# Scaling of the turned projection groups is split into token halves inside the next unit's low-part loop, with the retention gate's SiLU and product moved later

A Trainium2 kernel in raw Bass, reviewed for correctness before it was run.

## The reference

~~~python
import math
import jax, jax.numpy as jnp
from jax import lax
import numpy as np
D_MODEL = 2048
BATCH = 1
SEQ = 256
DEPTH = 2
N_DIFF_HEADS = 4
DIFF_HEAD_DIM = 128
DIFF_V_DIM = 2 * DIFF_HEAD_DIM
N_DIFF_MAPS = 2 * N_DIFF_HEADS
Q_BLOCK = 128
N_RET_HEADS = 4
RET_KEY_DIM = 256
RET_V_DIM = 256
RET_CHUNK = 128
ROPE_BASE = 10000.0
NUM_BUCKETS = 32
MAX_DISTANCE = 128
POOL_WINDOWS = (2, 4, 8, 16)
N_POOL_GROUPS = 4
POOL_GROUP_DIM = D_MODEL // N_POOL_GROUPS
D_FF = 5632
CONV_WIDTH = 3
EPS = 1e-6
NEG_INF = -1e30
DIFF_QK_WIDTH = N_DIFF_HEADS * 2 * DIFF_HEAD_DIM
DIFF_V_WIDTH = N_DIFF_HEADS * DIFF_V_DIM
RET_QK_WIDTH = N_RET_HEADS * RET_KEY_DIM
RET_V_WIDTH = N_RET_HEADS * RET_V_DIM
IN_SPLITS = (DIFF_QK_WIDTH, DIFF_QK_WIDTH, DIFF_V_WIDTH,
             RET_QK_WIDTH, RET_QK_WIDTH, RET_V_WIDTH, RET_V_WIDTH)
IN_WIDTH = sum(IN_SPLITS)
MIX_WIDTH = DIFF_V_WIDTH + RET_V_WIDTH
N_PAR_LAYERS = (DEPTH + 1) // 2
N_POOL_LAYERS = DEPTH // 2
kernel_name = "hybrid_diffattn_retention_pool_convffn"
def rms_norm(x, g):
    xf = x.astype(jnp.float32)
    y = xf * lax.rsqrt(jnp.mean(xf * xf, axis=-1, keepdims=True) + EPS)
    return (y * g.astype(jnp.float32)).astype(x.dtype)
def t5_bucket(dist):
    max_exact = NUM_BUCKETS // 2
    is_small = dist < max_exact
    df = jnp.maximum(dist, 1).astype(jnp.float32)
    large = max_exact + (jnp.log(df / max_exact) / math.log(MAX_DISTANCE / max_exact)
                         * (NUM_BUCKETS - max_exact)).astype(jnp.int32)
    large = jnp.minimum(large, NUM_BUCKETS - 1)
    return jnp.where(is_small, dist, large)
def diff_attention(q, k, v, rel_bias, lam, subln, lam_init):
    B, S, _ = q.shape
    H, M, dh = N_DIFF_HEADS, N_DIFF_MAPS, DIFF_HEAD_DIM
    q = q.reshape(B, S, M, dh).transpose(0, 2, 1, 3).astype(jnp.float32) * (dh ** -0.5)
    k = k.reshape(B, S, M, dh).transpose(0, 2, 1, 3).astype(jnp.float32)
    v = v.reshape(B, S, H, DIFF_V_DIM).transpose(0, 2, 1, 3).astype(jnp.float32)
    n_blk = S // Q_BLOCK
    q_blocks = jnp.moveaxis(q.reshape(B, M, n_blk, Q_BLOCK, dh), 2, 0)
    k_pos = jnp.arange(S)
    def block(args):
        blk, qb = args
        q_pos = blk * Q_BLOCK + jnp.arange(Q_BLOCK)
        dist = q_pos[:, None] - k_pos[None, :]
        bias = rel_bias[t5_bucket(jnp.maximum(dist, 0))]
        s = jnp.einsum('bmqd,bmkd->bmqk', qb, k) + jnp.moveaxis(bias, -1, 0).astype(jnp.float32)
        s = jnp.where(dist[None, None] >= 0, s, NEG_INF)
        p = jax.nn.softmax(s, axis=-1).reshape(B, H, 2, Q_BLOCK, S)
        a = p[:, :, 0] - lam * p[:, :, 1]
        return jnp.einsum('bhqk,bhkd->bhqd', a, v)
    o = lax.map(block, (jnp.arange(n_blk), q_blocks))
    o = jnp.moveaxis(o, 0, 2).reshape(B, H, S, DIFF_V_DIM).transpose(0, 2, 1, 3)
    o = rms_norm(o, subln) * (1.0 - lam_init)
    return o.reshape(B, S, DIFF_V_WIDTH)
def rotary(t, cos, sin):
    half = t.shape[-1] // 2
    t1, t2 = t[..., :half], t[..., half:]
    return jnp.concatenate([t1 * cos - t2 * sin, t1 * sin + t2 * cos], axis=-1)
def retention(q, k, v, g):
    B, S, _ = q.shape
    H, DK, DV, C = N_RET_HEADS, RET_KEY_DIM, RET_V_DIM, RET_CHUNK
    q = q.reshape(B, S, H, DK).transpose(0, 2, 1, 3).astype(jnp.float32)
    k = k.reshape(B, S, H, DK).transpose(0, 2, 1, 3).astype(jnp.float32)
    v = v.reshape(B, S, H, DV).transpose(0, 2, 1, 3).astype(jnp.float32)
    pos = jnp.arange(S, dtype=jnp.float32)
    inv_freq = 1.0 / (ROPE_BASE ** jnp.linspace(0.0, 1.0, DK // 2, dtype=jnp.float32))
    ang = pos[:, None] * inv_freq[None, :]
    cos, sin = jnp.cos(ang), jnp.sin(ang)
    q = rotary(q, cos, sin)
    k = rotary(k, cos, sin) * (DK ** -0.5)
    log_g = jnp.log(1.0 - 2.0 ** (-5.0 - jnp.arange(H, dtype=jnp.float32)))
    idx = jnp.arange(C, dtype=jnp.float32)
    rel = idx[:, None] - idx[None, :]
    inner_decay = jnp.where(rel[None] >= 0,
                            jnp.exp(jnp.maximum(rel, 0.0)[None] * log_g[:, None, None]), 0.0)
    q_decay = jnp.exp((idx + 1.0)[None, :] * log_g[:, None])[..., None]
    k_decay = jnp.exp((C - 1.0 - idx)[None, :] * log_g[:, None])[..., None]
    chunk_decay = jnp.exp(C * log_g)[:, None, None]
    n_chunk = S // C
    def to_chunks(t):
        return jnp.moveaxis(t.reshape(B, H, n_chunk, C, t.shape[-1]), 2, 0)
    def step(state, qkv):
        qc, kc, vc = qkv
        scores = jnp.einsum('bhid,bhjd->bhij', qc, kc) * inner_decay
        out = (jnp.einsum('bhij,bhje->bhie', scores, vc)
               + jnp.einsum('bhid,bhde->bhie', qc * q_decay, state))
        state = state * chunk_decay + jnp.einsum('bhjd,bhje->bhde', kc * k_decay, vc)
        return state, out
    state0 = jnp.zeros((B, H, DK, DV), jnp.float32)
    _, o = lax.scan(step, state0, (to_chunks(q), to_chunks(k), to_chunks(v)))
    o = jnp.moveaxis(o, 0, 2).reshape(B, H, S, DV)
    o = o * lax.rsqrt(jnp.mean(o * o, axis=-1, keepdims=True) + EPS)
    o = o.transpose(0, 2, 1, 3).reshape(B, S, RET_V_WIDTH)
    return o * jax.nn.silu(g.astype(jnp.float32))
def parallel_mixer(h, w_in, w_out, rel_bias, lq1, lk1, lq2, lk2, subln, layer_idx):
    proj = jnp.einsum('bsd,de->bse', h, w_in)
    offs = np.cumsum(IN_SPLITS)[:-1].tolist()
    aq, ak, av, rq, rk, rv, rg = jnp.split(proj, offs, axis=-1)
    lam_init = 0.8 - 0.6 * math.exp(-0.3 * layer_idx)
    lam = (jnp.exp(jnp.sum(lq1.astype(jnp.float32) * lk1.astype(jnp.float32)))
           - jnp.exp(jnp.sum(lq2.astype(jnp.float32) * lk2.astype(jnp.float32))) + lam_init)
    a_out = diff_attention(aq, ak, av, rel_bias, lam, subln, lam_init)
    r_out = retention(rq, rk, rv, rg)
    mixed = jnp.concatenate([a_out, r_out], axis=-1).astype(h.dtype)
    return jnp.einsum('bse,ed->bsd', mixed, w_out)
def pool_mixer(h, w_pool, scale):
    B, S, D = h.shape
    hg = h.astype(jnp.float32).reshape(B, S, N_POOL_GROUPS, POOL_GROUP_DIM)
    cs = jnp.cumsum(hg, axis=1)
    t = jnp.arange(1, S + 1, dtype=jnp.float32)
    groups = []
    for gi, w in enumerate(POOL_WINDOWS):
        c = cs[:, :, gi]
        lagged = jnp.pad(c, ((0, 0), (w, 0), (0, 0)))[:, :S]
        count = jnp.minimum(t, float(w))[None, :, None]
        groups.append((c - lagged) / count - hg[:, :, gi])
    pooled = jnp.stack(groups, axis=2).astype(h.dtype)
    y = jnp.einsum('bsgc,gce->bsge', pooled, w_pool).reshape(B, S, D)
    return y * scale
def conv_ffn(h, w_up, conv_w, conv_b, w_down):
    u = jnp.einsum('bsd,df->bsf', h, w_up)
    S = u.shape[1]
    y = conv_b
    for tap in range(CONV_WIDTH):
        shifted = jnp.pad(u, ((0, 0), (tap, 0), (0, 0)))[:, :S]
        y = y + shifted * conv_w[CONV_WIDTH - 1 - tap]
    val, gate = jnp.split(y, 2, axis=-1)
    return jnp.einsum('bsf,fd->bsd', jax.nn.silu(gate) * val, w_down)
def setup_inputs(seed: int = 0) -> dict:
    key = jax.random.key(seed)
    ks = jax.random.split(key, 20)
    f32 = jnp.float32
    nrm = lambda k, shape, s: jax.random.normal(k, shape, f32) * s
    return {
        "x": nrm(ks[0], (BATCH, SEQ, D_MODEL), 1.0),
        "rel_bias": nrm(ks[1], (NUM_BUCKETS, N_DIFF_MAPS), 0.5),
        "mix_norm": 1.0 + nrm(ks[2], (DEPTH, D_MODEL), 0.02),
        "ffn_norm": 1.0 + nrm(ks[3], (DEPTH, D_MODEL), 0.02),
        "final_norm": 1.0 + nrm(ks[4], (D_MODEL,), 0.02),
        "w_in": nrm(ks[5], (N_PAR_LAYERS, D_MODEL, IN_WIDTH), D_MODEL ** -0.5),
        "w_out": nrm(ks[6], (N_PAR_LAYERS, MIX_WIDTH, D_MODEL), MIX_WIDTH ** -0.5),
        "lam_q1": nrm(ks[7], (N_PAR_LAYERS, DIFF_HEAD_DIM), 0.1),
        "lam_k1": nrm(ks[8], (N_PAR_LAYERS, DIFF_HEAD_DIM), 0.1),
        "lam_q2": nrm(ks[9], (N_PAR_LAYERS, DIFF_HEAD_DIM), 0.1),
        "lam_k2": nrm(ks[10], (N_PAR_LAYERS, DIFF_HEAD_DIM), 0.1),
        "diff_subln": 1.0 + nrm(ks[11], (N_PAR_LAYERS, DIFF_V_DIM), 0.02),
        "pool_w": nrm(ks[12], (N_POOL_LAYERS, N_POOL_GROUPS, POOL_GROUP_DIM, POOL_GROUP_DIM), POOL_GROUP_DIM ** -0.5),
        "pool_scale": 1.0 + nrm(ks[13], (N_POOL_LAYERS, D_MODEL), 0.02),
        "w_up": nrm(ks[14], (DEPTH, D_MODEL, 2 * D_FF), D_MODEL ** -0.5),
        "conv_w": nrm(ks[15], (DEPTH, CONV_WIDTH, 2 * D_FF), CONV_WIDTH ** -0.5),
        "conv_b": nrm(ks[16], (DEPTH, 2 * D_FF), 0.01),
        "w_down": nrm(ks[17], (DEPTH, D_FF, D_MODEL), D_FF ** -0.5),
    }
def reference(x, rel_bias, mix_norm, ffn_norm, final_norm, w_in, w_out, lam_q1, lam_k1,
              lam_q2, lam_k2, diff_subln, pool_w, pool_scale, w_up, conv_w, conv_b, w_down):
    for l in range(DEPTH):
        h = rms_norm(x, mix_norm[l])
        if l % 2 == 0:
            i = l // 2
            x = x + parallel_mixer(h, w_in[i], w_out[i], rel_bias, lam_q1[i], lam_k1[i],
                                   lam_q2[i], lam_k2[i], diff_subln[i], l).astype(x.dtype)
        else:
            j = l // 2
            x = x + pool_mixer(h, pool_w[j], pool_scale[j]).astype(x.dtype)
        h = rms_norm(x, ffn_norm[l])
        x = x + conv_ffn(h, w_up[l], conv_w[l], conv_b[l], w_down[l]).astype(x.dtype)
    return rms_norm(x, final_norm)
_drawn_inputs = setup_inputs
def setup_inputs(seed=0):
    import zlib
    import numpy as np
    out = dict(_drawn_inputs(seed))
    spreads = {}
    factors = {'ffn_norm': 3.319,
     'final_norm': 2.865,
     'lam_k1': 3.146,
     'lam_q2': 3.07,
     'diff_subln': 5.341,
     'pool_scale': 4.934,
     'conv_b': 6.905}
    for name, (base, spread) in spreads.items():
        noise = np.random.default_rng([zlib.crc32(name.encode()), seed]).standard_normal(out[name].shape)
        drawn = base * np.exp(spread * noise) if base else spread * noise
        out[name] = __import__('jax').numpy.asarray(drawn.astype(out[name].dtype))
    for name, factor in factors.items():
        out[name] = (out[name] * factor).astype(out[name].dtype)
    return out
~~~

## The kernel before

This version passed the check below.

Parts that the change does not touch are left out, as marked.

~~~python
import math
from contextlib import ExitStack
import concourse.bass as bass
from concourse import mybir
ALU = mybir.AluOpType
ACT = mybir.ActivationFunctionType
AX = mybir.AxisListType
F32 = mybir.dt.float32
F32R = mybir.dt.float32r
P = 128
EPS = 1e-6
LAM_INIT = 0.8 - 0.6 * math.exp(-0.3 * 0)
POOL_WINDOWS = (2, 4, 8, 16)
RAW_SLOTS = 4
KT = 4
def trunk_kernel(nc, xT, rel_bias, norm_g, w_in, w_out, lam, subln, pool_w, pool_scale,
                 w_up, conv, w_down, bucket_onehot, rot_cos, rot_sin, decay, pool_matrix, ident_in, flip_in, outT):
    D, S = xT.shape
    DT = D // P
    DEPTH = w_up.shape[0]
    FF = w_down.shape[1]
    FT = FF // P
    COLS = KT * P
    PAIRS = FF // COLS
    DN_UNITS = FF // COLS
    DN_GROUPS = D // COLS
    UP_UNITS = D // COLS
    BD = rel_bias.shape[1]
    NB = rel_bias.shape[0]
    SPAN = bucket_onehot.shape[1]
    QK_SCALE = float(P) ** -0.5
    HEAD_V = 256
    GROUPS = [(0, "n"), (1024, "q"), (2048, "t"), (512, "q"), (1536, "q"), (2560, "t"),
              (3072, "q"), (4096, "q"), (5120, "t"), (3584, "q"), (4608, "q"), (5632, "t"),
              (6144, "q"), (6656, "f")]
    NG_IN = len(GROUPS)
    HALF = COLS // 2
    ACCS = [(G, 2 * half, 4 * G + 2 * half, 2) for G, (_, kind) in enumerate(GROUPS) if kind == "f" for half in range(2)]
    ACCS += [(G, 0, 4 * G, 4) for G, (_, kind) in enumerate(GROUPS) if kind != "f"]
    ACCS.sort()
    ACC_AT = {a[2]: i for i, a in enumerate(ACCS)}
    ACC_END = {a[2] + a[3] - 1: i for i, a in enumerate(ACCS)}
    ACC_OUT = [sum(2 if GROUPS[a[0]][1] in "nq" else 1 for a in ACCS[:i + 1]) for i in range(len(ACCS))]
    QUAD_GROUPS = [G for G, (_, kind) in enumerate(GROUPS) if kind == "q"]
    U_IN = 0
    U_OUT = U_IN + NG_IN * 4
    U_UP = [U_OUT + 16, 0]
    U_DN = [U_UP[0] + 8 * PAIRS, 0]
    U_POOL = U_DN[0] + DN_UNITS * DN_GROUPS
    U_UP[1] = U_POOL + 4
    U_DN[1] = U_UP[1] + 8 * PAIRS
    G_OUT = ACC_OUT[-1]
    G_UP = [G_OUT + 4, 0]
    G_DN = [G_UP[0] + 2 * PAIRS, 0]
    G_POOL = G_DN[0] + DN_GROUPS
    G_UP[1] = G_POOL + 4
    G_DN[1] = G_UP[1] + 2 * PAIRS
    DN_USES = [(DN_UNITS - s + RAW_SLOTS - 1) // RAW_SLOTS for s in range(RAW_SLOTS)]
    R_IN = [0] * 4
    R_OUT = [NG_IN] * 4
    R_UP = [[n + 4 for n in R_OUT], None]
    R_DN = [[n + 2 * PAIRS for n in R_UP[0]], None]
    R_POOL = [n + DN_GROUPS * m for n, m in zip(R_DN[0], DN_USES)]
    R_UP[1] = [n + 1 for n in R_POOL]
    R_DN[1] = [n + 2 * PAIRS for n in R_UP[1]]
    H_BASE = [0, DT, 2 * DT, 3 * DT]
    NORM_COLS = [slice(0, S + 2), slice(0, S), slice(S, S + 2), slice(0, S), slice(0, S)]
    SQ_GROUPS = [4, 4, 3, 4, 3]
    SQ_ADDS = [5, 5, 7, 5, 4]
    SQ_BASE = [sum(SQ_ADDS[:n]) for n in range(6)]
    POOL_BANKS = [4, 6, 0, 2]
    ATTN_START = (12, 15, 24, 27)
    RET_START = (39, 42, 47, 49)
    bounce = nc.dram_tensor("turned_rows", (P, 4 * S), F32, kind="Internal").ap()
    scratch = nc.dram_tensor("bias_strip", (BD, SPAN), F32, kind="Internal").ap()
    TURN = 32
    NEAR = [P + w for w in POOL_WINDOWS]
    ctx = ExitStack()
    with ctx:
        mixer = ExitStack()
        def sb(name, shape, dt=F32, stack=ctx):
            return stack.enter_context(nc.sbuf_tensor(name, shape, dt))
# ... lines 83 to 128 left out
        CONSTS = [(relb[0:NB, :], rel_bias), (onehot[:, :], bucket_onehot), (lamv[:, :], lam),
                  (ident[:, :], ident_in), (flip[:, :], flip_in), (sub[:, :], subln)]
        TABLES = [(cos[:, :], rot_cos), (sin[:, :], rot_sin), (dec[:, :, :], decay), (pscale[:, :], pool_scale),
                  (pool_m[:, :, :], pool_matrix), (cw[:, :, :, :], conv)]
        N_CONST = len(CONSTS)
        N_TABLE = len(TABLES)
# ... lines 135 to 139 left out
        ps = ctx.enter_context(nc.psum_tensor("ps", [P, 8, 512], F32))
        def sem(name):
            return ctx.enter_context(nc.semaphore(name))
# ... lines 143 to 249 left out
        def _(sp):
# ... lines 251 to 258 left out
            def move_quads(n):
                for k, G in enumerate(QUAD_GROUPS):
                    if n == 4 * G + 8:
                        sp.wait_ge(rows_turned, k + 1)
# ... lines 263 to 324 left out
        def _(pe):
            def wide_unit(n, base, bank, first, last, moving, ready=None, in_rows=None):
                for kt in range(KT):
                    pe.wait_ge(lo_done, base + KT * n + kt + 1)
# ... lines 329 to 334 left out
                    def narrow(m):
                        return pe.matmul(ps[:, bank + m, S:2 * S], lo[:, kt, m * P:(m + 1) * P], mv[:, 0:S],
                                         start=False, stop=last and kt == KT - 1, skip_group_check=True)
                    if in_rows is None or kt in in_rows:
                        for row in (0, 2):
# ... lines 340 to 385 left out
            def final_mean(bank):
# ... lines 387 to 396 left out
                for copy in range(2):
# ... lines 398 to 400 left out
                    mm.then_inc(rstd_mm, 1)
            def half_unit(n, acc, first, last, j):
                for kt in range(KT):
                    pe.wait_ge(lo_done, KT * n + kt + 1)
                    for a in range(2):
# ... lines 406 to 410 left out
                        for m in range(2):
                            c = slice(a * HALF + m * P, a * HALF + (m + 1) * P)
                            mm = pe.matmul(acc[:, m, S:2 * S], lo[:, kt, c], mv[:, 0:S], start=False,
                                           stop=last and kt == KT - 1 and a == 1, skip_group_check=True)
                    mm.then_inc(w_used, 1)
            def narrow_unit(n, acc, first, last):
                for kt in range(KT):
                    t = KT * n + kt
# ... lines 419 to 427 left out
                    for m in range(4):
                        c, out = slice(m * P, (m + 1) * P), acc[:, m // 2, (m % 2) * S:(m % 2 + 1) * S]
                        mm = pe.matmul(out, hi[:, kt, c], xl, start=False, stop=last and kt == KT - 1,
                                       skip_group_check=True)
                    mm.then_inc(w_used, 1)
            def token_unit(n, acc, first, last, j, ready=None, src=h, base=0):
                for kt in range(KT):
                    pe.wait_ge(lo_done, base + KT * n + kt + 1)
                    if ready is not None:
                        ready(kt)
                    for t in range(2):
# ... lines 439 to 442 left out
                        pe.matmul(acc[:, t, :], xh, lo[:, kt, :], start=False, stop=False, skip_group_check=True)
                        mm = pe.matmul(acc[:, t, :], xl, hi[:, kt, :], start=False, stop=last and kt == KT - 1,
                                       skip_group_check=True)
                    mm.then_inc(w_used, 1)
# ... lines 447 to 535 left out
            for n in range(U_OUT):
                G, j = divmod(n, 4)
                if n in ACC_AT:
                    i = ACC_AT[n]
                    if i >= 2 and ACCS[i - 2][0] in QUAD_GROUPS:
                        pe.wait_ge(rows_turned, QUAD_GROUPS.index(ACCS[i - 2][0]) + 1)
                    elif i >= 2:
                        pe.wait_ge(evacuated, ACC_OUT[i - 2])
# ... lines 544 to 568 left out
            for g in range(4):
                G = G_OUT + g
# ... lines 571 to 579 left out
            for l in range(DEPTH):
# ... lines 581 to 609 left out
                def up(i, first):
                    for gt in range(2):
                        G = G_UP[l] + gt
# ... lines 613 to 631 left out
                for g in range(DN_GROUPS):
                    G = G_DN[l] + g
# ... lines 634 to 645 left out
        def _(sc_e):
# ... lines 647 to 711 left out
            def first_half_in(i):
                _, _, n, units = ACCS[i]
                sc_e.wait_ge(w_used, KT * (n + units))
                a_.activation(acc_out(i), acc_banks(i)[:, :, 0:S], ACT.Copy).then_inc(half_in, 1)
            def ret_gate(g):
                sc_e.wait_ge(evacuated, 20 + 2 * (g + 1))
                a_.activation(gate[:, 4 * g:4 * g + 4, :], gate[:, 4 * g:4 * g + 4, :], ACT.Silu).then_inc(gated_r, 1)
            def mixed_hi(n):
                sc_e.wait_ge(mix_f32, 2 * (n + 1))
                a_.activation(mixed[:, 2 * n:2 * n + 2, 0:S], mt[:, :, :], ACT.Copy).then_inc(mix_hi, 1)
            sc_e.dma_start(gains[:, :, :], norm_g).then_inc(g_in, 16)
            sc_e.wait_ge(setup, 2)
            a_.activation(spare[:, :], eps[:, :], ACT.Copy)
            for n in range(2):
                for kt in range(KT):
                    if n or kt:
                        sc_e.wait_ge(x_piece(n, kt), 16)
                        h_one(n, kt, 0)
                    sc_e.wait_ge(w_piece(n, kt), 16)
                    if n:
                        sc_e.wait_ge(w_used, kt + 1)
                    a_.activation(hi[:, kt, :], raw[:, n, kt, :], ACT.Copy).then_inc(hi_done, 1)
                    if not n and not kt:
                        sc_e.wait_ge(g_in, 16)
                        sc_e.wait_ge(x_piece(n, kt), 16)
                        h_one(n, kt, 0)
            for n in range(2, 4):
                sc_e.wait_ge(x_in[n], 16)
                h_one(n, 0, 0)
                w_hi(n, 0, n, 16, lambda kt: h_one(n, kt + 1, 0) if kt < 3 else None)
            def beside_hi(n):
                def between(kt):
                    if kt != 1:
                        return
                    if n in (8, 33, 54):
                        a_.activation(spare[:, :], eps[:, :], ACT.Exp if n == 8 else ACT.Sqrt if n == 33 else ACT.Silu)
                    if n == 9:
                        sc_e.wait_ge(lam_sum, 1)
                        a_.activation(lamp[:, 2:4], ps[:, 5, 0:2], ACT.Exp).then_inc(lam_exp, 1)
                    for a, at in enumerate(ATTN_START):
                        if n == at + 2:
                            exps(a)
                    if n == 34:
                        head_root(0, 4)
                    if n in (35, 37, 39, 41):
                        mixed_hi((n - 35) // 2)
                    if n == 55:
                        ret_gate(0)
                return between
            for n in range(4, U_OUT):
                w_hi(n, 0, n % 4, 16 * (n // 4 + 1), beside_hi(n))
                if n == 4:
                    sc_e.wait_ge(w_used, KT * 4)
                    for b in range(2):
                        last = a_.activation(mirrored(qb[0][:, 2 * b:2 * b + 2, :]),
                                             by_block(acc_banks(0)[:, b, :].rearrange("p (t s) -> p t s", t=2)), ACT.Copy)
                    last.then_inc(evacuated, 2)
                    square(0, 0)
                    square(0, 1)
                if n == 5:
                    square(0, 2)
                    square(0, 3)
                if n - 1 in ACC_END and GROUPS[(n - 1) // 4][1] == "f":
                    first_half_in(ACC_END[n - 1])
                if n == 7:
                    root(0, 7)
                    sc_e.wait_ge(strip_mm, 1)
                    a_.activation(strip, ps[0:BD, 4, 0:SPAN], ACT.Copy).then_inc(strip_sb, 1)
                    sc_e.wait_ge(strip_sb, 1)
                    sc_e.dma_start(scratch, strip).then_inc(strip_out, 16)
                if n == 9:
                    sc_e.wait_ge(strip_out, 16)
                    sc_e.dma_start(bias[:, :, :], bass.AP(scratch.tensor, 0, [[1, P], [SPAN, BD], [1, S]])
                                   ).then_inc(bias_in, 16)
                for a, at in enumerate(ATTN_START):
                    if n == at + 3:
                        keep_turned(a)
                    if n == at + 4:
                        keep_head(a)
                for r, at in enumerate(RET_START):
                    if n == at + 2:
                        keep_head(4 + r)
                if n == 46:
                    head_root(4, 6)
                if n == 53:
                    head_root(6, 8)
            def beside_out(n):
                def between(kt):
                    if n == 1 and kt == 1:
                        ret_gate(1)
                    if n == 1 and kt == 2:
                        mixed_hi(5)
                    if n == 2 and kt == 1:
                        mixed_hi(6)
                return between
            for n in range(16):
                g = n // 4 - 1
                spread = n >= 4 and n % 4 == 1
                w_hi(U_OUT + n, 0, n % 4, 16 * (R_OUT[0] + n // 4 + 1),
                     h_spread(g, 1, G_OUT + g + 1) if spread else beside_out(n))
                if n == 0:
                    first_half_in(len(ACCS) - 1)
                    mixed_hi(4)
                if n == 2:
                    mixed_hi(7)
                if spread:
                    square(1, g)
            def conv0(q, i, l, gt, ms=range(4)):
                y = yg if gt else yv
                sc_e.wait_ge(u_ready, q + 1)
                for m in ms:
                    t = i * 4 + gt * FT + m
                    a_.activation(y[:, m, :], u[:, m, :], ACT.Identity, scale=cw[:, l, bass.ds(t, 1), 2],
                                  bias=cw[:, l, bass.ds(t, 1), 3]).then_inc(y0, 1)
            def first_half(l):
                sc_e.wait_ge(w_used, KT * (U_UP[l] + 4))
                sc_e.wait_ge(y2, l * 8 * PAIRS)
                b = wide_bank(G_UP[l])
                a_.activation(u[:, :, :], ps[:, b:b + 4, 0:S], ACT.Copy).then_inc(sum_a, 1)
            def rows_away(Gv):
                sc_e.wait_ge(evacuated, Gv + 1)
                sc_e.dma_start(bounce, turned_u).then_inc(rows_out, 16)
            def quads_back(past, kt):
                if kt == 1:
                    sc_e.wait_ge(rows_out, past)
                for q in ((), (0, 1), (2,), (3,))[kt]:
                    there = quads_u[q * TURN:(q + 1) * TURN, :].rearrange("f (b e) -> f b e", b=4)
                    here = bounce.rearrange("(b f) (q e) -> q f b e", b=4, q=4)[q]
                    sc_e.dma_start(there, here).then_inc(quad_in[q], 16)
            def silu(q):
                sc_e.wait_ge(y2, q * 4 + 4)
# ... lines 843 to 847 left out
            for l in range(DEPTH):
                if l == 1:
                    def project_out(g, ts=range(2)):
                        sc_e.wait_ge(w_used, KT * (U_POOL + g + 1))
                        if g == 3:
                            sc_e.wait_ge(pooled_mm, 1)
                        for t in ts:
                            a_.activation(z_of[g][:, t, :], ps[:, POOL_BANKS[g] + t, :], ACT.Copy,
                                          scale=rstd[:, S + t:S + t + 1]).then_inc(z_ready, 1)
# ... lines 857 to 990 left out
        def _(ve):
# ... lines 992 to 1013 left out
                    ve.wait_ge(sq_added, SQ_BASE[3] - 2)
                    ve.tensor_tensor(sqt[:, 0, :], sqt[:, 0, :], sqt[:, 1, :], ALU.add).then_inc(sq_added, 1)
                if step == 2:
                    ve.wait_ge(sq_added, SQ_BASE[3] - 1)
                    ve.tensor_tensor(sqacc[:, 0, :], sqacc[:, 0, :], sqt[:, 0, :], ALU.add).then_inc(sq_added, 1)
            def h_lo_group(n, g, gain, ms=range(4)):
                for m in ms:
                    t = 4 * g + m
                    ve.wait_ge(h_hi, H_BASE[n] + t + 1)
                    ve.scalar_tensor_tensor(h[:, t, S:2 * S], x[:, t, :], gains[:, gain, t:t + 1],
                                            h[:, t, 0:S].bitcast(F32), ALU.mult, ALU.subtract).then_inc(h_lo, 1)
            def invert(n, kt=None):
                w = NORM_COLS[n]
                if kt is None:
                    ve.wait_ge(rms_done, n + 1)
                else:
                    if kt == 0:
                        ve.wait_ge(rms_done, n + 1)
                    w = slice(kt * (S // 4), (kt + 1) * (S // 4) + (w.stop - S if kt == 3 else 0))
                ins = ve.reciprocal(rstd[:, w], rms[:, w])
                if kt is None or kt == 3:
                    ins.then_inc(rstd_ready, 1)
            def take_out(i):
                G, t, n, units = ACCS[i]
                acc = acc_banks(i)
                kind = GROUPS[G][1]
                if kind == "t":
                    ve.wait_ge(w_used, KT * (n + units))
                    for t in range(2):
                        last = ve.tensor_scalar(vb[G // 3 % 2][:, t, :], acc[:, t, :], rstd[:, S + t:S + t + 1], None, ALU.mult)
                    last.then_inc(evacuated, 1)
                    return
                if G >= 12:
                    ve.wait_ge(biased, 8)
                dst = acc_out(i)
                halves = sum(GROUPS[a[0]][1] == "f" for a in ACCS[:i + 1])
                ve.wait_ge(half_in, halves)
                ve.tensor_tensor(dst, dst, acc[:, :, S:2 * S], ALU.add).then_inc(half_sum, 1)
                ve.wait_ge(half_sum, halves)
                ve.tensor_tensor(dst, dst, rstd_2, ALU.mult).then_inc(evacuated, 1)
            def turn_rows(G):
                ve.wait_ge(w_used, KT * (4 * G + 4))
                rows = acc_banks(ACC_AT[4 * G]).rearrange("p t (m q f) -> p q (t m) f", m=4, q=4)
                ve.transpose(turned_u.rearrange("p (q k s) -> p q k s", q=4, k=8), rows).then_inc(rows_turned, 1)
            def scale_quads(G):
                for b in range(4):
                    ve.wait_ge(quad_there[b], 64 * (QUAD_GROUPS.index(G) + 1))
                ve.wait_ge(rstd_ready, 1)
                if G == 12:
                    ve.wait_ge(biased, 8)
                dst = gate[:, 0:4, :] if G == 12 else (qb, kb)[G % 3][G // 3 % 2][:, :, :]
                for t in range(2):
                    quads = quads_u.rearrange("p (b t m s) -> p t m b s", b=4, t=2, m=4)[:, t]
                    r = rstd[:, t * P:(t + 1) * P].rearrange("p (b s) -> p b s", b=4).unsqueeze(1).to_broadcast([P, 4, 4, TURN])
                    out = mirrored(dst)[:, :, t, :] if G == 3 else dst[:, :, t * P:(t + 1) * P]
                    last = ve.tensor_tensor(out.rearrange("p m (b s) -> p m b s", b=4), quads, r, ALU.mult)
                last.then_inc(evacuated, 2)
            def scale_first():
                ve.wait_ge(evacuated, 2)
                ve.wait_ge(rstd_ready, 1)
                for b in range(2):
                    q = mirrored(qb[0][:, 2 * b:2 * b + 2, :])
                    ve.tensor_tensor(q, q, by_block(rstd_2), ALU.mult)
            def softmax_front(a):
                ve.wait_ge(score_mm, a + 1)
                if a == 0:
                    ve.wait_ge(bias_in, 16)
                else:
                    ve.wait_ge(map2, 2 * a)
                ve.scalar_tensor_tensor(sc[:, :, 0:S], ps[:, 4:6, 0:S], QK_SCALE, bias[:, 2 * a:2 * a + 2, :],
                                        ALU.mult, ALU.add).then_inc(biased, 1)
                ve.scalar_tensor_tensor(sc[:, :, S:S + P], ps[:, 4:6, S:S + P], QK_SCALE, bias[:, 2 * a:2 * a + 2, P:2 * P],
                                        ALU.mult, ALU.add).then_inc(biased, 1)
                ve.wait_ge(biased, 2 * a + 2)
                ve.tensor_reduce(mx[:, 0:2], sc[:, :, 0:S], AX.X, ALU.max).then_inc(rowmax, 1)
                ve.tensor_reduce(mx[:, 2:4], sc[:, :, S:S + P], AX.X, ALU.max).then_inc(rowmax, 1)
                ve.wait_ge(rowmax, 2 * a + 2)
                ve.tensor_scalar(negmx[:, :], mx[:, :], -1.0, None, ALU.mult).then_inc(negmaxed, 1)
            def softmax_back(a):
                ve.wait_ge(exped, 4 * a + 4)
                ve.reciprocal(rden[:, :], den[:, :]).then_inc(inverted, 1)
                ve.wait_ge(inverted, 2 * a + 1)
                if a == 0:
                    ve.wait_ge(lam_done, 2)
                ve.tensor_scalar(rden[:, 1:4:2], rden[:, 1:4:2], lamv[:, 0:1], None, ALU.mult).then_inc(inverted, 1)
                ve.wait_ge(inverted, 2 * a + 2)
                if a:
                    ve.wait_ge(turned, a)
                for b, cols in enumerate((slice(0, S), slice(S, S + P))):
                    ve.tensor_scalar(am[:, cols], sc[:, 0, cols], rden[:, 2 * b:2 * b + 1], None, ALU.mult).then_inc(map1, 1)
                ve.wait_ge(map1, 2 * a + 2)
                for b, cols in enumerate((slice(0, S), slice(S, S + P))):
                    ve.scalar_tensor_tensor(am[:, cols], sc[:, 1, cols], rden[:, 2 * b + 1:2 * b + 2], am[:, cols],
                                            ALU.mult, ALU.add).then_inc(map2, 1)
            def fold_head(n):
                ve.wait_ge(head_kept, 2 * (n + 1))
                ve.tensor_tensor(sqo[:, 0, :], sqo[:, 0, :], sqo[:, 1, :], ALU.add).then_inc(sqo_folded, 1)
            def keep_ssq(n):
                ve.wait_ge(ssq_mm, n + 1)
                if n == 4:
                    ve.wait_ge(mix_f32, 8)
# ... lines 1115 to 1119 left out
            def mix_attn(n):
# ... lines 1121 to 1124 left out
                for t in range(2):
                    ve.scalar_tensor_tensor(mt[:, t, :], heads[:, 2 * n + t, :], sub[:, t:t + 1], ssq[:, n, :],
                                            ALU.mult, ALU.mult).then_inc(mix_f32, 1)
            def norm_ret(n):
                invert_head(n)
                hs = heads[:, 2 * (n - 4):2 * (n - 4) + 2, :]
                r = ssq[:, n - 4, :].unsqueeze(1).to_broadcast([P, 2, S])
                ve.tensor_tensor(hs, hs, r, ALU.mult).then_inc(ret_normed, 1)
            def mix_ret(n):
                i = n - 4
                ve.wait_ge(ret_normed, i + 1)
                ve.wait_ge(mix_lo, n)
                ve.wait_ge(gated_r, i // 2 + 1)
                ve.tensor_tensor(mt[:, :, :], heads[:, 2 * i:2 * i + 2, :], gate[:, 2 * i:2 * i + 2, :],
                                 ALU.mult).then_inc(mix_f32, 2)
            def mixed_lo(n):
                ve.wait_ge(mix_hi, n + 1)
                ve.wait_ge(mix_f32, 2 * (n + 1))
                ve.tensor_tensor(mixed[:, 2 * n:2 * n + 2, S:2 * S], mt[:, :, :], mixed[:, 2 * n:2 * n + 2, 0:S].bitcast(F32),
                                 ALU.subtract).then_inc(mix_lo, 1)
            def decay_scores(r):
                ve.wait_ge(rscore_mm, r + 1)
                ve.wait_ge(head_mm, 4 + r)
                if r == 0:
                    ve.wait_ge(map2, 8)
                    ve.wait_ge(table_in, 16 * N_TABLE)
                ve.tensor_tensor(sc[:, 0, 0:S], ps[:, 4, 0:S], dec[:, r, :], ALU.mult).then_inc(decayed, 1)
                ve.tensor_tensor(sc[:, 0, S:S + P], ps[:, 4, S:S + P], dec[:, r, 0:P], ALU.mult).then_inc(decayed, 1)
            def add_mixed(g):
                ve.wait_ge(w_used, KT * (U_OUT + 4 * (g + 1)))
                b, xs = wide_bank(G_OUT + g), x[:, 4 * g:4 * g + 4, :]
                ve.tensor_tensor(xs, ps[:, b:b + 4, 0:S], xs, ALU.add).then_inc(x_half, 1)
                ve.wait_ge(x_half, g + 1)
                ve.tensor_tensor(xs, ps[:, b:b + 4, S:2 * S], xs, ALU.add).then_inc(evacuated, 1)
            ve.memset(ones[:, :], 1.0).then_inc(setup, 1)
            ve.memset(eps[:, :], EPS).then_inc(setup, 1)
            ve.memset(relb[NB:NB + 1, :], 1.0).then_inc(setup, 1)
            for n in range(4):
                for kt in range(KT):
                    w_lo(n, 0, n, [kt])
                    h_lo_group(0, n, 0, [kt])
            def beside_lo(n):
                def between(kt):
                    if n == 8:
                        invert(0, kt)
                    if n == 9 and kt == 0:
                        scale_first()
                    if n in (34, 36, 38, 40) and kt == 2:
                        invert_head((n - 34) // 2)
                    if n == 55 and kt == 1:
                        norm_ret(6)
                return between
            for n in range(4, U_OUT):
                w_lo(n, 0, n % 4, between=beside_lo(n))
                if n == 4:
                    add_squares(0, 1)
                if n == 5:
                    add_squares(0, 2)
                if n == 6:
                    add_squares(0, 3)
                    fold_squares(0)
                if n == 5:
                    ve.wait_ge(c_in, 16 * N_CONST)
                    ve.tensor_tensor(lamp[:, 0:2], lamv[:, 0:2], lamv[:, 2:4], ALU.mult).then_inc(lam_prod, 1)
                    ve.tensor_scalar(sub[:, :], sub[:, :], 1.0 - LAM_INIT, None, ALU.mult).then_inc(setup, 1)
                if (n - 6) // 4 in QUAD_GROUPS and n % 4 == 2:
                    scale_quads((n - 6) // 4)
                if n - 1 in ACC_END and n > 4:
                    if (n - 1) // 4 in QUAD_GROUPS:
                        turn_rows((n - 1) // 4)
                    else:
                        take_out(ACC_END[n - 1])
                if n == 9:
                    ve.wait_ge(lam_exp, 1)
                    ve.tensor_tensor(lamv[:, 1:2], lamp[:, 3:4], lamp[:, 2:3], ALU.subtract).then_inc(lam_done, 1)
                    ve.wait_ge(lam_done, 1)
                    ve.tensor_scalar(lamv[:, 0:1], lamv[:, 1:2], -LAM_INIT, None, ALU.add).then_inc(lam_done, 1)
                for a, at in enumerate(ATTN_START):
                    if n == at + 1:
                        softmax_front(a)
                    if n == at + 2:
                        softmax_back(a)
                    if n == at + 4:
                        fold_head(a)
                    if n == at + 5:
                        keep_ssq(a)
                for r, at in enumerate(RET_START):
                    if n == at + 1:
                        decay_scores(r)
                    if n == at + 2:
                        fold_head(4 + r)
                    if n == at + 3:
                        keep_ssq(4 + r)
                if n in (35, 37, 39, 41):
                    mixed_lo((n - 35) // 2)
                if n in (34, 36, 38, 40):
                    mix_attn((n - 34) // 2)
                if n in (47, 49):
                    norm_ret(4 + (n - 47) // 2)
                if n == 55:
                    mix_ret(4)
            def beside_out(n):
                def between(kt):
                    if n == 0 and kt == 1:
                        norm_ret(7)
                    if n == 1 and kt == 0:
                        mixed_lo(4)
                    if n == 1 and kt == 1:
                        mix_ret(5)
                    if n == 1 and kt == 3:
                        mixed_lo(5)
                    if n == 2 and kt == 0:
                        mix_ret(6)
                    if n == 2 and kt == 2:
                        mixed_lo(6)
                return between
            for n in range(16):
                g = n // 4 - 1
                spread = n >= 4 and n % 4 == 2
                w_lo(U_OUT + n, 0, n % 4, between=(lambda kt: h_lo_group(1, g, 1, [kt])) if spread else beside_out(n))
                if g >= 1 and n % 4 == 3:
                    add_squares(1, g)
                if n == 0:
                    take_out(len(ACCS) - 1)
                if n == 2:
                    mix_ret(7)
                    mixed_lo(7)
                if n >= 4 and n % 4 == 0:
                    add_mixed(n // 4 - 1)
            def up_add(l):
                b = wide_bank(G_UP[l])
                ve.wait_ge(sum_a, l + 1)
                ve.tensor_tensor(u[:, :, :], u[:, :, :], ps[:, b:b + 4, S:2 * S], ALU.add).then_inc(evacuated, 1)
            def up_scale(l):
                ve.wait_ge(evacuated, G_UP[l] + 1)
                ve.tensor_tensor(u[:, :, :], u[:, :, :], rstd_4, ALU.mult).then_inc(u_ready, 1)
            def turn_up(unit_end, Gp):
                ve.wait_ge(w_used, unit_end)
                b = wide_bank(Gp)
                rows = ps[:, b:b + 2, :].rearrange("p t (m q f) -> p q (t m) f", m=4, q=4)
                ve.transpose(turned_u.rearrange("p (q k s) -> p q k s", q=4, k=8), rows).then_inc(evacuated, 1)
            def scale_turned(q, past):
                ve.wait_ge(y2, q * 4)
                for q in range(4):
                    ve.wait_ge(quad_in[q], past)
                for t in range(2):
                    quads = quads_u.rearrange("p (b t m s) -> p t m b s", b=4, t=2, m=4)[:, t]
                    out = u[:, :, t * P:(t + 1) * P].rearrange("p m (b s) -> p m b s", b=4)
                    r = rstd[:, t * P:(t + 1) * P].rearrange("p (b s) -> p b s", b=4).unsqueeze(1).to_broadcast([P, 4, 4, TURN])
                    scaled = ve.tensor_tensor(out, quads, r, ALU.mult)
                scaled.then_inc(u_ready, 1)
            def tap1(q, i, l, gt, ms=range(4)):
                y = yg if gt else yv
                for m in ms:
                    t = i * 4 + gt * FT + m
                    ve.wait_ge(y0, q * 4 + m + 1)
                    ve.scalar_tensor_tensor(y[:, m, 1:S], u[:, m, 0:S - 1], cw[:, l, bass.ds(t, 1), 1], y[:, m, 1:S],
                                            ALU.mult, ALU.add).then_inc(y1, 1)
            def tap0(q, i, l, gt):
                y = yg if gt else yv
                for m in range(4):
                    t = i * 4 + gt * FT + m
                    ve.wait_ge(y1, q * 4 + m + 1)
                    ve.scalar_tensor_tensor(y[:, m, 2:S], u[:, m, 0:S - 2], cw[:, l, bass.ds(t, 1), 0], y[:, m, 2:S],
                                            ALU.mult, ALU.add).then_inc(y2, 1)
            def gate_values(p):
                ve.wait_ge(silu_done, p + 1)
                ve.tensor_tensor(yg[:, :, :], yv[:, :, :], yg[:, :, :], ALU.mult).then_inc(gated, 1)
            def act_lo_pair(p, i):
                ve.wait_ge(act_hi, p + 1)
# ... lines 1295 to 1313 left out
            for l in range(DEPTH):
                if l == 1:
                    def pool_out(g):
                        ve.wait_ge(pooled_mm, g + 1)
                        b = POOL_BANKS[g]
                        for m in range(4):
                            t = 4 * g + m
                            last = ve.scalar_tensor_tensor(x[:, t, :], ps[:, b + m // 2, (m % 2) * S:(m % 2 + 1) * S],
                                                         pscale[:, t:t + 1], x[:, t, :], ALU.mult, ALU.add)
                        last.then_inc(evacuated, 1)
                    w_lo(U_POOL, 0, 0)
                    add_down(0, 3)
# ... lines 1326 to 1443 left out
            for t, many in ((4, 2), (6, 2), (8, 4), (12, 2), (14, 2)):
                ve.tensor_tensor(x[:, t:t + many, :], rstd_ps.unsqueeze(1).to_broadcast([P, many, S]),
                                 x[:, t:t + many, :], ALU.mult).then_inc(out_ready, 1)
        @block.gpsimd
        def _(pool_e):
            g_ = nc.gpsimd
            rot_n = [0]
            def rotate(buf, i):
# ... lines 1452 to 1455 left out
                if rot_n[0]:
                    pool_e.wait_ge(rotated, rot_n[0])
                g_.tensor_tensor(rot[:, 0, :], t1, cos[:, :], ALU.mult)
                g_.tensor_tensor(rot[:, 1, :], t2, sin[:, :], ALU.mult)
                g_.tensor_tensor(rot[:, 2, :], t1, sin[:, :], ALU.mult)
                mark(g_.tensor_tensor(t2, t2, cos[:, :], ALU.mult))
                pool_e.wait_ge(rotA, rot_n[0])
                g_.tensor_tensor(t1, rot[:, 0, :], rot[:, 1, :], ALU.subtract)
# ... lines 1464 to 1476 left out
            pool_e.wait_ge(rstd_copied, 1)
            g_.tensor_tensor(x[:, 0:4, :], x[:, 0:4, :], rstd_4, ALU.mult).then_inc(out_pool, 1)
def _constants(S):
    import numpy as np
# ... lines 1481 to 1505 left out
def kernel(**inputs):
# ... lines 1507 to 1511 left out
    S = a["x"].shape[1]
# ... lines 1513 to 1540 left out
    for name, v in arrays.items():
        v = np.ascontiguousarray(v)
        feed[f"in_{name}"] = v
        args.append(nc.dram_tensor(f"in_{name}", v.shape, mybir.dt.from_np(v.dtype), kind="ExternalInput").ap())
    out = nc.dram_tensor("out_T", (a["x"].shape[2], S), F32, kind="ExternalOutput").ap()
# ... lines 1546 to 1549 left out
~~~

## The change

The change spreads the vector engine's work. `scale_quads` used to run whole after unit 4G+6; it now runs as two token halves beside the first two weight slices of unit 4G+7, each half adding one to `evacuated`. Group 10 keeps its place at unit 46. To match the later group 12, `ret_gate(0)` moves to the end of unit 55 on the scalar engine, and `mix_ret(4)` moves into the first output-projection unit.

~~~diff
--- before.py
+++ after.py
@@ -754,10 +754,8 @@
                     if n == 34:
                         head_root(0, 4)
                     if n in (35, 37, 39, 41):
                         mixed_hi((n - 35) // 2)
-                    if n == 55:
-                        ret_gate(0)
                 return between
             for n in range(4, U_OUT):
                 w_hi(n, 0, n % 4, 16 * (n // 4 + 1), beside_hi(n))
                 if n == 4:
@@ -794,8 +792,10 @@
                 if n == 46:
                     head_root(4, 6)
                 if n == 53:
                     head_root(6, 8)
+                if n == 55:
+                    ret_gate(0)
             def beside_out(n):
                 def between(kt):
                     if n == 1 and kt == 1:
                         ret_gate(1)
@@ -1054,21 +1054,20 @@
             def turn_rows(G):
                 ve.wait_ge(w_used, KT * (4 * G + 4))
                 rows = acc_banks(ACC_AT[4 * G]).rearrange("p t (m q f) -> p q (t m) f", m=4, q=4)
                 ve.transpose(turned_u.rearrange("p (q k s) -> p q k s", q=4, k=8), rows).then_inc(rows_turned, 1)
-            def scale_quads(G):
+            def scale_quads(G, ts=range(2)):
                 for b in range(4):
                     ve.wait_ge(quad_there[b], 64 * (QUAD_GROUPS.index(G) + 1))
                 ve.wait_ge(rstd_ready, 1)
                 if G == 12:
                     ve.wait_ge(biased, 8)
                 dst = gate[:, 0:4, :] if G == 12 else (qb, kb)[G % 3][G // 3 % 2][:, :, :]
-                for t in range(2):
+                for t in ts:
                     quads = quads_u.rearrange("p (b t m s) -> p t m b s", b=4, t=2, m=4)[:, t]
                     r = rstd[:, t * P:(t + 1) * P].rearrange("p (b s) -> p b s", b=4).unsqueeze(1).to_broadcast([P, 4, 4, TURN])
                     out = mirrored(dst)[:, :, t, :] if G == 3 else dst[:, :, t * P:(t + 1) * P]
-                    last = ve.tensor_tensor(out.rearrange("p m (b s) -> p m b s", b=4), quads, r, ALU.mult)
-                last.then_inc(evacuated, 2)
+                    ve.tensor_tensor(out.rearrange("p m (b s) -> p m b s", b=4), quads, r, ALU.mult).then_inc(evacuated, 1)
             def scale_first():
                 ve.wait_ge(evacuated, 2)
                 ve.wait_ge(rstd_ready, 1)
                 for b in range(2):
@@ -1168,8 +1167,10 @@
                     if n == 8:
                         invert(0, kt)
                     if n == 9 and kt == 0:
                         scale_first()
+                    if n % 4 == 3 and (n - 7) // 4 in QUAD_GROUPS and n != 47 and kt < 2:
+                        scale_quads((n - 7) // 4, [kt])
                     if n in (34, 36, 38, 40) and kt == 2:
                         invert_head((n - 34) // 2)
                     if n == 55 and kt == 1:
                         norm_ret(6)
@@ -1186,10 +1187,10 @@
                 if n == 5:
                     ve.wait_ge(c_in, 16 * N_CONST)
                     ve.tensor_tensor(lamp[:, 0:2], lamv[:, 0:2], lamv[:, 2:4], ALU.mult).then_inc(lam_prod, 1)
                     ve.tensor_scalar(sub[:, :], sub[:, :], 1.0 - LAM_INIT, None, ALU.mult).then_inc(setup, 1)
-                if (n - 6) // 4 in QUAD_GROUPS and n % 4 == 2:
-                    scale_quads((n - 6) // 4)
+                if n == 46:
+                    scale_quads(10)
                 if n - 1 in ACC_END and n > 4:
                     if (n - 1) // 4 in QUAD_GROUPS:
                         turn_rows((n - 1) // 4)
                     else:
@@ -1220,12 +1221,12 @@
                 if n in (34, 36, 38, 40):
                     mix_attn((n - 34) // 2)
                 if n in (47, 49):
                     norm_ret(4 + (n - 47) // 2)
-                if n == 55:
-                    mix_ret(4)
             def beside_out(n):
                 def between(kt):
+                    if n == 0 and kt == 0:
+                        mix_ret(4)
                     if n == 0 and kt == 1:
                         norm_ret(7)
                     if n == 1 and kt == 0:
                         mixed_lo(4)
~~~

## The check

The check is the build for the chip, then a run in the instruction-level simulator with its race detector on. The run must end, and the outputs must be finite and agree with the reference within bounds. The ways it can end:

A. it passes
B. a data race: two accesses to the same memory (SBUF, PSUM or DRAM) that nothing orders, a PSUM bank conflict among them
C. a semaphore race: a wait that different increments can meet, or an increment or clear that is not ordered with a wait and can change what the wait sees
D. deadlock or hang: instructions wait on each other for ever, whether the build finds the cycle, the simulator stops, or the run times out
E. NaN or inf turns up in an output or on the way
F. wrong values: finite, but they differ from the reference by more than the check allows
G. a read of memory that was never written or still holds another tile's data, or an access out of bounds
H. the build refuses the kernel: no space, an operand or instruction that the hardware rules do not allow, or a check of the builder such as low-precision accumulation
I. the chip stops the program with an error

## The review, before the run

**Where the new calls land.** `QUAD_GROUPS` is [1, 3, 4, 6, 7, 9, 10, 12]. Scaling ran at n = 10, 18, 22, 30, 34, 42, 46, 54. It now runs at n = 11, 19, 23, 31, 35, 43, 46, 55. Each group still gets both halves, because `kt < 2` yields `[0]` and `[1]`. The `n != 47` exclusion pairs with `if n == 46: scale_quads(10)`.

**`turned_u` and `quads_u` reuse: safe.** The tightest pairs are 3→4, 6→7 and 9→10. Their scales at 19, 31 and 43 still precede `turn_rows` at 20, 32 and 44 on the same in-order engine. `sp` waits on `rows_turned` before it moves the next group. Each half also waits on all four `quad_there` counts.

**`qb`/`kb` consumers: safe by count.** Group 1 is scaled at 11, before attention at 12. Groups 3 and 4 finish by 23, before attention at 24. Groups 6 and 7 finish by 35, before retention at 39. Writing later only relaxes the overwrite hazards on these buffers.

**`evacuated` totals.** `ACC_OUT` is 2, 4, 5, 7, 9, 10, 12, 14, 15, 17, 19, 20, 22, 23, 24. Two increments of 1 keep the total at 24. A threshold that falls between the increments of two groups keeps its meaning only if those increments also keep their group order.
- `take_out(2)` at 12 follows the scale at 11.
- `take_out(5)` at 24 follows the scale at 23.
- `take_out(8)` at 36 follows the scale at 35.
- `take_out(11)` at 48 follows the scale at 46.
- Group 12 breaks the order. The first half of group 13 covers units 52 and 53, so `ACC_END[53]` makes the vector engine run `take_out(13)` at n = 54. Previously `scale_quads(12)` stood just ahead of it in the same trip. Now it comes a unit later.

The tail of the count before was 20 (group 11), 22 (group 12), 23 (`take_out(13)`), 24. It is now 20, 21 (`take_out(13)`), 22 (group 12, t = 0), 23 (group 12, t = 1), 24.

**Least trusted place: `ret_gate(0)`.** Its wait is unchanged: `sc_e.wait_ge(evacuated, 20 + 2 * (g + 1))`, which is 22. It then applies SiLU in place to `gate[:, 0:4, :]`, all 256 tokens. At 22 only columns 0–127 are guaranteed. The t = 1 `tensor_tensor` still has to write `gate[:, 0:4, 128:256]`.

Moving the call behind `w_hi(55)` does not supply the missing order. As the opening units show with `sc_e.wait_ge(w_used, kt + 1)`, the high part waits for the PE to use the previous unit's slice. For unit 55 that means unit 54, which needs only the vector engine's low part of unit 54. No wait there reaches slice 1 of unit 55, where the t = 1 half is issued. The scalar read and write and the vector write therefore overlap in address with no edge between them. A late vector write would also replace SiLU values with raw gates. Timing may usually hide this, since the PE paces `w_hi`, but ordering does not.

**Not a semaphore race.** The late increments all come from the vector engine in program order, so 22 is always the same increment, just the wrong one.

**Other moves.** `ret_gate(1)` waits for 24, which still follows everything. `mix_ret(4)` waits on `gated_r`, and `mixed_hi(4)` waits on `mix_f32` after output unit 0, so no cycle appears. `mix_ret(4)` precedes `norm_ret(7)` and `mixed_lo(4)` in vector order. The access patterns and arithmetic of each half are unchanged, so neither the build rules nor the numerics change.

A: 0.09, B: 0.81, C: 0.03, D: 0.02, E: 0.01, F: 0.03, G: 0.005, H: 0.003, I: 0.002

Forecast: B

## The result

The version failed with a data race.

~~~text
RaceCondition: Single-core race (core 0)
READ(bias) without proper synchronization with prior op WRITE(bias) which is DVE instruction #378, but this READ is only synchronized with DVE instructions through #376.
Prior Instruction I-10804 : DVE TensorTensor wait:S[biased]>=8 out=[dt.float32@bias_set+128:[[2048, 128], [256, 4], [1, 128]]] in=[dt.float32@sqacc_set+128:[[1024, 128], [32, 4], [256, 4], [1, 32]], dt.float32@rstd_set+128:[[258, 128], [0, 4], [1, 128]]] op=AluOpType.mult  update:S[evacuated]++1
Current Instruction I-7952 : ACT Activation wait:S[evacuated]>=22 out=[dt.float32@bias_set:[[2048, 128], [1, 1024]]] in=[dt.float32@bias_set:[[2048, 128], [1, 1024]], 0, 1, 0] func=ActivationFunctionType.Silu  update:S[gated_r]++1
~~~

## The repair

A later version passed the same check. Against the failing version:

~~~diff
--- before.py
+++ after.py
@@ -708,19 +708,19 @@
             def head_root(lo_h, hi_h):
                 sc_e.wait_ge(ssq_kept, hi_h)
                 c = slice(lo_h % 4, lo_h % 4 + hi_h - lo_h)
                 a_.activation(ssq[:, c, :], ssq[:, c, :], ACT.Sqrt, scale=1.0 / HEAD_V, bias=eps[:, :]).then_inc(head_rms, 1)
             def first_half_in(i):
                 _, _, n, units = ACCS[i]
                 sc_e.wait_ge(w_used, KT * (n + units))
                 a_.activation(acc_out(i), acc_banks(i)[:, :, 0:S], ACT.Copy).then_inc(half_in, 1)
             def ret_gate(g):
-                sc_e.wait_ge(evacuated, 20 + 2 * (g + 1))
+                sc_e.wait_ge(evacuated, G_OUT - 1 + g)
                 a_.activation(gate[:, 4 * g:4 * g + 4, :], gate[:, 4 * g:4 * g + 4, :], ACT.Silu).then_inc(gated_r, 1)
             def mixed_hi(n):
                 sc_e.wait_ge(mix_f32, 2 * (n + 1))
                 a_.activation(mixed[:, 2 * n:2 * n + 2, 0:S], mt[:, :, :], ACT.Copy).then_inc(mix_hi, 1)
             sc_e.dma_start(gains[:, :, :], norm_g).then_inc(g_in, 16)
             sc_e.wait_ge(setup, 2)
             a_.activation(spare[:, :], eps[:, :], ACT.Copy)
             for n in range(2):
                 for kt in range(KT):
~~~

## Why

**The fault.** `evacuated` is one running count, and `ret_gate` waits for a literal value of it: `sc_e.wait_ge(evacuated, 20 + 2 * (g + 1))`, which is 22 for g = 0. The change altered which increment brings the count to 22 and left the wait as it was.

**The arithmetic.** `ACC_OUT` runs 2, 4, 5, 7, 9, 10, 12, 14, 15, 17, 19, 20, 22, 23, 24. `take_out(11)`, issued at unit 48, brings the count to 20.

In the earlier version unit 54 ran `scale_quads(12)` first. Its `last.then_inc(evacuated, 2)` sat on the second token half and moved the count from 20 to 22. `take_out(13)` followed in the same trip and made 23. Thus 22 meant that both halves of group 12 were written.

After the change, group 12 is scaled beside `w_lo` of unit 55, through `n % 4 == 3 and (n - 7) // 4 in QUAD_GROUPS`. `take_out(13)` is still at unit 54, because `ACC_END` has an entry for unit 53. The vector engine now counts as follows:
- `take_out(13)`: 21
- group 12, t = 0: 22
- group 12, t = 1: 23
- `take_out(14)`, after output unit 0: 24

So 22 now says only that tokens 0–127 of `gate[:, 0:4, :]` are in place. `ret_gate(0)` reads and rewrites all 256.

**The message.** The prior write goes to `bias_set+128` with pattern `[256, 4], [1, 128]`, which is columns 128–255 of four rows of 256. It takes its inputs from `sqacc_set+128` and `rstd_set+128`, and carries `wait:S[biased]>=8`. That is the t = 1 half of `scale_quads(12)`.

The current instruction is the SiLU over `[1, 1024]` from offset 0 of `bias_set`, waiting `S[evacuated]>=22`. `gate` is therefore a view of the bias buffer. The wait reaches DVE instruction #376, while the write is #378, which agrees with the t = 0 half being #376. Instruction #377 is probably the low part of a slice of unit 55, but the body of `w_lo` is left out.

Two parts of the change are needed together: splitting the increment into two of 1, and moving group 12 behind `take_out(13)`. Had the split alone been made, with both halves still ahead of `take_out(13)`, 22 would have stayed on the t = 1 half (not run).

**The repair.** One line changes: `sc_e.wait_ge(evacuated, G_OUT - 1 + g)`. `G_OUT` is `ACC_OUT[-1]`, or 24, so the threshold is 23 for g = 0 and 24 for g = 1. The first is the increment attached to the t = 1 write, so the SiLU starts after both halves are done. The second equals the old value, so `ret_gate(1)` is unchanged.

This is a cure: the wait now names the completion that the read depends on. It adds no cycle, because `ret_gate(0)` follows `w_hi` of unit 55 in scalar order. The passing run agrees.

The repair leaves the moves of `ret_gate(0)` and `mix_ret(4)` and the split of the other groups as they were. They are not the fault. For the other quad groups the new trip still comes before the next `take_out`, so the order of the count holds.

**Not settled.** No run shows whether the output values of the failing version were wrong. The tool calls the write the prior operation, so in that run it came before the SiLU, by timing alone.

## On a chip

It could do harm on a chip: if the SiLU ran before the t = 1 write finished, tokens 128–255 of four gate tiles would be computed from old buffer contents, and a late write would put unactivated gates over the result. This rests on the code and on the Trainium skill's "Trainium Architecture — The Big Picture", which says the engines synchronise only through semaphores and calls unsynchronised access to the same memory a real hazard. How often the timing would expose it was not run.

## The review in hindsight

The review was right in both letter and place. The deciding step was to write the tail of `evacuated` before and after, "20, 21 (`take_out(13)`), 22 (group 12, t = 0), 23 (group 12, t = 1), 24", and to hold it against the unchanged wait for 22. The tool's addresses confirm the half it named, `gate[:, 0:4, 128:256]`.

It also went on to ask whether the later position of `ret_gate(0)` might order the two by another path. That was worth asking, since a later call can look like enough. The answer leaned on inference: it took the wait inside `w_hi` from the opening units, "As the opening units show with `sc_e.wait_ge(w_used, kt + 1)`", while the body of `w_hi` is left out. The message, which finds the read synchronised only through #376, bears out the conclusion.

It ruled out a semaphore race for a sound reason: in the lines shown, the increments from 20 to 24 come from one engine in program order, so the value 22 always has the same source.

## What to carry to other kernels

When one semaphore counts completions from several producers on an engine, moving a producer past another can change what some of its values mean, even if the total stays the same. After any move or split of increments, list the running count in issue order and check every wait that names a number against the exact instruction that now reaches it. Splitting one write into parts needs the reader's threshold no lower than the count that the last part it reads brings. A later position of the reader on another engine gives no order by itself.
